# A change to a kernel

A Trainium2 kernel in Tile for eight cores. Each change is traced through the code before it is run; then its result is given, and at the end why.

## The inputs

From the reference program:

~~~python
D_MODEL = 1024
BATCH = 1
SEQ = 2048
DEPTH = 1
CHUNK = 64
LRU_WIDTH = 512
LRU_HEADS = 8
LRU_HEAD_DIM = LRU_WIDTH // LRU_HEADS
LRU_CONV_WIDTH = 4
LRU_C = 8.0
GMLP_WIDTH = 512
GMLP_GROUPS = 4
GMLP_GROUP_DIM = GMLP_WIDTH // GMLP_GROUPS
GMLP_BLOCK = 128
MIX_WIDTH = LRU_WIDTH + GMLP_WIDTH
IN_COLS = 2 * LRU_WIDTH + 2 * GMLP_WIDTH
D_FF = 3 * D_MODEL
FFN_CONV_WIDTH = 3
N_MOD = 6
EPS = 1e-6
kernel_name = "hybrid_rglru_gmlp_convffn_block"
_first_inputs = setup_float32
_narrow_inputs = setup_float32
~~~

The reference program's inputs, by name, type and shape, before any split over the cores:

~~~text
x: bfloat16 [1, 2048, 1024]
c: bfloat16 [1, 1024]
w_ada: bfloat16 [1, 1024, 6144]
b_ada: bfloat16 [1, 6144]
g_mix_pre: bfloat16 [1, 1024]
g_mix_post: bfloat16 [1, 1024]
w_in: bfloat16 [1, 1024, 2048]
conv_w: bfloat16 [1, 4, 512]
conv_b: bfloat16 [1, 512]
w_rgate: bfloat16 [1, 8, 64, 64]
b_rgate: bfloat16 [1, 8, 64]
w_igate: bfloat16 [1, 8, 64, 64]
b_igate: bfloat16 [1, 8, 64]
lru_a: bfloat16 [1, 512]
v_norm_g: bfloat16 [1, 512]
v_norm_b: bfloat16 [1, 512]
w_spatial: bfloat16 [1, 4, 128, 128]
b_spatial: bfloat16 [1, 4, 128]
g_lru_out: bfloat16 [1, 512]
g_gmlp_out: bfloat16 [1, 512]
w_out: bfloat16 [1, 1024, 1024]
g_ffn_pre: bfloat16 [1, 1024]
g_ffn_post: bfloat16 [1, 1024]
w_up: bfloat16 [1, 1024, 6144]
ffn_conv_w: bfloat16 [1, 3, 6144]
ffn_conv_b: bfloat16 [1, 6144]
w_down: bfloat16 [1, 3072, 1024]
~~~

## The kernel

This version passes the check below.

~~~python
import contextlib
from concourse import bass, mybir
from concourse.libnrt import (
    TRN2_NUM_CORES_PER_NODE,
    PhysicalAddress,
    get_dma_mask_from_physical,
    logical_to_physical_core_id,
)
from concourse.masks import make_identity
AF = mybir.ActivationFunctionType
OP = mybir.AluOpType
F32 = mybir.dt.float32
BF = mybir.dt.bfloat16
AX = mybir.AxisListType
ET = mybir.EngineType
EPS = 1e-6
ALL8 = ("core_a", "core_b", "hbm")
EARLY = 9
def input_shard_spec():
    return {"c": (None, ALL8), "w_ada": (None, ALL8, None)}
def kernel(tc, ins, outs):
    nc = tc.nc
    ins = {k: v[:] for k, v in ins.items()}
    out = outs[0][:][0]
    x = ins["x"][0]
    groups = [list(range(8))]
    w_in, w_out, w_up, w_down = (ins[k][0] for k in ("w_in", "w_out", "w_up", "w_down"))
    w_ada = ins["w_ada"][0]
    sync_dep = mybir.DependencyInfo(mybir.DependencyClass.Sync, mybir.DependencyReason.DATA)
    with (
        tc.sbuf_pool(name="const", bufs=1) as cp,
        tc.sbuf_pool(name="ring", bufs=8) as wp,
        tc.sbuf_pool(name="work", bufs=2) as tp,
        tc.psum_pool(name="ps", bufs=8) as pp,
        contextlib.ExitStack() as stack,
        tc.manual_schedule(engines={ET.PE, ET.Activation, ET.DVE, ET.Pool, ET.SP}),
    ):
        mp = stack.enter_context(tc.sbuf_pool(name="mid", bufs=1))
        def ps(shape=(128, 512), dt=F32):
            return pp.tile(list(shape), dt, tag="ps", name="ps")
        def rows(ap):
            return ap.flatten().rearrange("(r p) -> r p", p=128)
        V, A, P, T = nc.vector, nc.scalar, nc.gpsimd, nc.tensor
        flight = []
        def stream(dst, src, after=None):
            d = nc.sync.dma_start(out=dst, in_=src)
            if len(flight) >= 3:
                tc.add_manual_dep(d.ins, flight[-3], sync_dep, reason="bounded queue")
            if after is not None:
                tc.add_manual_dep(d.ins, after, sync_dep, reason="after a send")
            flight.append(d.ins.name)
        def kmaj(w, c0, after=None, nm="wk"):
            t = wp.tile([128, 8, 512], BF, tag="w", name=nm)
            src = w[:, c0 : c0 + 512].rearrange("(k p) c -> p k c", p=128)
            stream(t[:, 0:4, :], src[:, 0:4, :])
            stream(t[:, 4:8, :], src[:, 4:8, :], after)
            return t
        def rmaj(w, r0, after=None, nm="wr"):
            t = wp.tile([128, 4, 1024], BF, tag="w", name=nm)
            src = w[r0 : r0 + 512, :].rearrange("(k p) c -> p k c", p=128)
            stream(t[:, 0:2, :], src[:, 0:2, :])
            stream(t[:, 2:4, :], src[:, 2:4, :], after)
            return t
        ones = cp.tile([128, 512], BF, name="ones")
        V.memset(ones[:], 1.0)
        xb = cp.tile([128, 2, 1024], BF, name="xb")
        xh = mp.tile([4, 1024], BF, name="xh")
        spid = nc.sync.partition_id()
        xq = mp.tile([128, 32], BF, name="xq")
        x_halo_rows = x[bass.ds((spid * 256 + 2044) % 2048, 4), :]
        nc.sync.dma_start(out=xb[:, 1, :], in_=x[bass.ds(spid * 256 + 128, 128), :])
        nc.sync.dma_start(out=xq[:], in_=x_halo_rows.rearrange("r (a b) -> (r a) b", b=32))
        nc.sync.dma_start(out=xb[:, 0, :], in_=x[bass.ds(spid * 256, 128), :])
        nc.sync.dma_start(out=xh[:], in_=x_halo_rows)
        c_t = cp.tile([128, 1], BF, name="c_t")
        A.dma_start(out=c_t[:], in_=ins["c"].rearrange("a p -> p a"))
        ada01 = mp.tile([128, 2048], BF, tag="m4a", name="ada01")
        A.dma_start(out=ada01[:, 0:1024], in_=w_ada[:, 0:1024])
        A.dma_start(out=ada01[:, 1024:2048], in_=w_ada[:, 1024:2048])
        la = cp.tile([128, 4], BF, name="la")
        A.dma_start(out=la[:], in_=ins["lru_a"][0].rearrange("(b p) -> p b", p=128))
        dum = cp.tile([128, 1], F32, name="dum")
        A.activation(dum[:], ones[:, 0:1], AF.Tanh)
        def rowset(names, eng, nm):
            n = sum(k for _, k in names)
            t = mp.tile([n, 128], BF, name=nm)
            off, pos = {}, 0
            for name, k in names:
                eng.dma_start(out=t[pos : pos + k, :], in_=rows(ins[name]))
                off[name] = pos
                pos += k
            return t, off
        pE, offE = rowset(
            [("b_ada", 48), ("g_mix_pre", 8), ("conv_w", 16), ("conv_b", 4), ("b_rgate", 4), ("b_igate", 4)], P, "pE"
        )
        parts, everys = [], []
        for i, n in enumerate((16, 8, 24)):
            parts.append(cp.tile([128, n], F32, name=f"part{i}"))
            everys.append(cp.tile([128, 8, n], F32, name=f"every{i}"))
        class Gather:
            def __init__(self, dst, name):
                self.dst = dst
                self.ctx = tc.collective(replica_groups=groups, shared_outs=[dst], sems=1, stream=name)
                self.cc = self.ctx.__enter__()
            def send(self, src):
                cc = self.cc
                (recv,) = cc.sems
                inc = cc.remote_dma_broadcast_einops(self.dst, src, remote_sem=recv, repeat="R p f -> S p R f")
                cc.wait_inc(recv, inc, acquire=[self.dst])
                self.ctx.__exit__(None, None, None)
        x_mod0 = Gather(everys[0][:], "mod0")
        ident = cp.tile([128, 128], BF, name="ident")
        make_identity(nc, ident[:])
        o128 = cp.tile([128, 128], BF, name="o128")
        P.memset(o128[:], 1.0 / 128)
        mhalf = cp.tile([128, 2], F32, name="mhalf")
        V.memset(mhalf[:], -0.5)
        mrow = cp.tile([128, 8], F32, name="mrow")
        V.memset(mrow[:], 1.0)
        V.memset(mrow[:, 0:1], 0.0)
        cA = cp.tile([128, 4, 9], F32, name="cA")
        cH = cp.tile([128, 4, 9], F32, name="cH")
        V.memset(cA[:], 0.0)
        V.memset(cH[:], 0.0)
        hall = cp.tile([128, 9, 16], BF, name="hall")
        V.memset(hall[:, 0, :], 0.0)
        wg = []
        for nm in ("w_rgate", "w_igate"):
            t = cp.tile([128, 4, 128], BF, name="bd_" + nm)
            V.memset(t[:], 0.0)
            wg.append(t)
        blk = mp.tile([128, 4], F32, name="blk")
        V.memset(blk[:], 0.0)
        for r_ in range(4):
            V.memset(blk[r_ * 32 : r_ * 32 + 32, r_ : r_ + 1], 1.0)
        zeros = mp.tile([128, 256], F32, name="zeros")
        V.memset(zeros[:], 0.0)
        vpid = V.partition_id()
        maskrow = mp.tile([128, 259], BF, name="maskrow")
        V.memset(maskrow[:], 1.0)
        V.tensor_copy(out=maskrow[:, 0:3], in_=mrow[:, bass.ds(vpid, 1)].broadcast_to([128, 3]))
        def tiny(nm, n=1, p=128, bufs=2):
            return tp.tile([p, n], F32, tag=nm, name=nm, bufs=bufs)
        def pw(dst, src):
            n = src.shape[-1]
            P.tensor_tensor(out=dst, in0=src, in1=mhalf[: src.shape[0], 0:n], op=OP.pow)
        def keep_busy(n, w=512):
            pw_ = ps()
            for _ in range(n):
                T.matmul(pw_[:, 0:w], lhsT=ones[:, 0:128], rhs=ones[:, 0:w], start=True, stop=True)
        keep_busy(5)
        cth = cp.tile([128, 1], F32, name="cth")
        A.activation(cth[:], c_t[:], AF.Tanh, scale=0.5)
        chalf = cp.tile([128, 1], F32, name="chalf")
        V.tensor_scalar(out=chalf[:], in0=c_t[:], scalar1=0.5, scalar2=None, op0=OP.mult)
        cact = cp.tile([128, 1], BF, name="cact")
        V.scalar_tensor_tensor(out=cact[:], in0=cth[:], scalar=1.0, in1=chalf[:], op0=OP.add, op1=OP.mult)
        def mod_mm(pm, src, b0, b1):
            for b in range(b0, b1):
                T.matmul(pm[:, b : b + 1], lhsT=src[:, b * 128 : (b + 1) * 128], rhs=cact[:], start=True, stop=True)
        pm0 = ps((128, 16))
        mod_mm(pm0, ada01, 0, 8)
        keep_busy(3)
        mod_mm(pm0, ada01, 8, 16)
        keep_busy(1, 256)
        ab = cp.tile([128, 4], F32, name="ab")
        e = cp.tile([128, 4], F32, name="e")
        d = cp.tile([128, 4], F32, name="d")
        s = cp.tile([128, 4], F32, name="s")
        s2 = cp.tile([128, 4], F32, name="s2")
        acc = cp.tile([128, 4], F32, name="acc")
        relu = cp.tile([128, 4], F32, name="relu")
        sp2 = cp.tile([128, 4], F32, name="sp2")
        spm4 = cp.tile([128, 4], F32, name="spm4")
        def softplus():
            yield V.tensor_scalar(out=d[:], in0=e[:], scalar1=2.0, scalar2=None, op0=OP.add)
            yield V.reciprocal(out=d[:], in_=d[:])
            yield V.tensor_tensor(out=s[:], in0=e[:], in1=d[:], op=OP.mult)
            yield V.tensor_tensor(out=s2[:], in0=s[:], in1=s[:], op=OP.mult)
            yield V.tensor_scalar(out=acc[:], in0=s2[:], scalar1=1.0 / 13, scalar2=None, op0=OP.mult)
            for kk in (11, 9, 7, 5, 3):
                yield V.scalar_tensor_tensor(
                    out=acc[:], in0=acc[:], scalar=1.0 / kk, in1=s2[:], op0=OP.add, op1=OP.mult
                )
            yield V.scalar_tensor_tensor(out=acc[:], in0=acc[:], scalar=1.0, in1=s[:], op0=OP.add, op1=OP.mult)
            yield V.scalar_tensor_tensor(
                out=sp2[:], in0=acc[:], scalar=4.0, in1=relu[:], op0=OP.mult, op1=OP.add
            )
            yield V.tensor_scalar(out=spm4[:], in0=sp2[:], scalar1=-2.0, scalar2=None, op0=OP.mult)
        soft = softplus()
        def step(n):
            for _ in range(n):
                next(soft, None)
        xn = mp.tile([128, 2, 1024], BF, tag="m4b", name="xn")
        scr = tp.tile([128, 1024], BF, tag="scq", name="scq")
        xhs = mp.tile([4, 1024], BF, name="xhs")
        xhq = mp.tile([128, 32], BF, name="xhq")
        sah, sch, rh = tiny("sah"), tiny("sch"), tiny("rh")
        sums = {t: (tiny("sa"), tiny("sb"), tiny("sc"), tiny("r")) for t in (1, 0)}
        rx = {}
        def stat_a(t):
            sa, sb, sc, r = sums[t]
            A.activation(scr[:, 0:512], xb[:, t, 0:512], AF.Square, accum_out=sa[:])
            V.scalar_tensor_tensor(
                out=scr[:, 512:1024], in0=xb[:, t, 512:1024], scalar=1.0, in1=xb[:, t, 512:1024],
                op0=OP.mult, op1=OP.mult, accum_out=sb[:],
            )
        def stat_b(t):
            sa, sb, sc, r = sums[t]
            V.tensor_scalar(out=sc[:], in0=sb[:], scalar1=sa[:], scalar2=1024 * EPS, op0=OP.add, op1=OP.add)
            pw(r[:], sc[:])
            rx[t] = r
        def xnorm(t):
            V.tensor_scalar(
                out=xn[:, t, :], in0=xb[:, t, :], scalar1=rx[t][:], scalar2=32.0, op0=OP.mult, op1=OP.mult
            )
        stat_a(1)
        A.activation(xhq[:], xq[:], AF.Square, accum_out=sah[:])
        pxh = ps((4, 1))
        T.matmul(pxh[:], lhsT=blk[:], rhs=sah[:], start=True, stop=True)
        keep_busy(3)
        stat_b(1)
        p0_copy = V.tensor_copy(out=parts[0][:], in_=pm0[:, 0:16]).ins.name
        V.tensor_scalar(out=sch[0:4], in0=pxh[:], scalar1=1024 * EPS, scalar2=None, op0=OP.add)
        pw(rh[0:4], sch[0:4])
        x_mod0.send(parts[0][:])
        x_mod1 = Gather(everys[1][:], "mod1")
        stat_a(0)
        A.activation(ab[:], la[:], AF.Abs)
        A.activation(e[:], ab[:], AF.Exp, scale=-1.0)
        xnorm(1)
        stat_b(0)
        V.tensor_scalar(out=xhs[:], in0=xh[:], scalar1=rh[0:4], scalar2=32.0, op0=OP.mult, op1=OP.mult)
        step(2)
        xnorm(0)
        cE = cp.tile([128, 84], F32, name="cE")
        ptE = ps((128, 84), BF)
        banks = [ps((128, 3, 260), BF) for _ in range(3)]
        def bank(k, lo, hi):
            return banks[k // 3][:, k % 3, lo:hi]
        def transp(t):
            for k in range(8):
                T.transpose(bank(k, 4 + t * 128, 132 + t * 128), xn[:, t, k * 128 : (k + 1) * 128], ident[:])
        T.transpose(ptE[:], pE[:], ident[0:84, 0:84])
        A.copy(cE[:], ptE[:])
        transp(1)
        for k in range(8):
            T.transpose(bank(k, 0, 4), xhs[:, k * 128 : (k + 1) * 128], ident[0:4, 0:4])
        sh1 = cp.tile([128, 16], F32, name="sh1")
        V.tensor_reduce(out=sh1[:], in_=everys[0][:].rearrange("p r f -> p f r"), axis=AX.X, op=OP.add)
        def colE(name, i=0, n=1):
            return cE[:, offE[name] + i : offE[name] + i + n]
        transp(0)
        dconv = mp.tile([128, 4, 4, 128], BF, name="dconv")
        def diag(b, eng):
            for k in range(4):
                w = colE("conv_w", 4 * k + b)
                if eng is V or eng is None and k > 1:
                    V.tensor_scalar(out=dconv[:, b, k, :], in0=ident[:], scalar1=w, scalar2=None, op0=OP.mult)
                else:
                    A.activation(dconv[:, b, k, :], ident[:], AF.Copy, scale=w)
        S1 = cp.tile([128, 8], F32, name="S1")
        step(1)
        V.tensor_tensor(out=sh1[:], in0=sh1[:], in1=colE("b_ada", 0, 16), op=OP.add)
        step(1)
        V.scalar_tensor_tensor(
            out=S1[:], in0=sh1[:, 8:16], scalar=1.0, in1=colE("g_mix_pre", 0, 8), op0=OP.add, op1=OP.mult
        )
        step(1)
        V.tensor_scalar(out=relu[:], in0=la[:], scalar1=-2.0, scalar2=0.0, op0=OP.mult, op1=OP.max)
        hT = mp.tile([128, 8, 288], BF, name="hT")
        def modulate(eng, dst, src, k, S, sh):
            if eng is V:
                V.tensor_scalar(
                    out=dst, in0=src, scalar1=S[:, k : k + 1], scalar2=sh[:, k : k + 1], op0=OP.mult, op1=OP.add
                )
            else:
                A.activation(dst, src, AF.Identity, scale=S[:, k : k + 1], bias=sh[:, k : k + 1])
        KORD = (0, 3, 1, 2, 4, 5, 6, 7)
        for k in KORD:
            modulate(A if k // 3 == 1 else V, hT[:, k, 28:288], bank(k, 0, 260), k, S1, sh1)
            step(k // 3 != 1)
        diag(0, A)
        diag(1, None)
        diag(2, A)
        win = {}
        t = wp.tile([128, 8, 512], BF, tag="w", name="win0")
        src0 = w_in[:, 0:512].rearrange("(k p) c -> p k c", p=128)
        stream(t[:, 0:4, :], src0[:, 0:4, :])
        stream(t[:, 4:6, :], src0[:, 4:6, :], p0_copy)
        stream(t[:, 6:8, :], src0[:, 6:8, :])
        win[0] = t
        for i, nm in enumerate(("w_rgate", "w_igate")):
            wv = ins[nm][0].rearrange("(b two) i j -> two i b j", two=2)
            for h in range(2):
                nc.sync.dma_start(out=wg[i][h * 64 : h * 64 + 64, :, h * 64 : h * 64 + 64], in_=wv[h])
        ada2 = mp.tile([128, 1024], BF, name="ada2")
        stream(ada2[:], w_ada[:, 2048:3072])
        win[3] = kmaj(w_in, 1536, None, "win3")
        win[2] = kmaj(w_in, 1024, None, "win2")
        win[1] = kmaj(w_in, 512, None, "win1")
        wout = {}
        wout[0] = rmaj(w_out, 0, None, "wout0")
        wsp = mp.tile([128, 4, 128], BF, name="wsp")
        P.dma_start(out=wsp[:], in_=ins["w_spatial"][0].rearrange("g i j -> i g j"))
        vnb = mp.tile([128, 512], BF, name="vnb")
        P.dma_start(out=vnb[:], in_=ins["v_norm_b"].broadcast_to([128, 512]))
        bsp = mp.tile([128, 512], BF, name="bsp")
        P.dma_start(out=bsp[:], in_=ins["b_spatial"].rearrange("a g i -> a (g i)").broadcast_to([128, 512]))
        pL, offL = rowset(
            [("g_mix_post", 8), ("g_ffn_pre", 8), ("g_ffn_post", 8), ("g_lru_out", 4), ("g_gmlp_out", 4),
             ("v_norm_g", 4)], P, "pL",
        )
        pb = mp.tile([96, 128], BF, name="pb")
        pc = mp.tile([96, 128], BF, name="pc")
        fcw = rows(ins["ffn_conv_w"])
        P.dma_start(out=pb[:], in_=fcw[0:96, :])
        P.dma_start(out=pc[0:48, :], in_=fcw[96:144, :])
        P.dma_start(out=pc[48:96, :], in_=rows(ins["ffn_conv_b"]))
        av = mp.tile([128, 4, 256], F32, name="av")
        qv = mp.tile([128, 4, 256], F32, name="qv")
        hl = mp.tile([128, 4, 256], F32, name="hl")
        Ac = mp.tile([128, 4, 256], F32, name="Ac")
        carry = cp.tile([128, 2, 4], F32, name="carry")
        pz, zbs, pxs, xcbs, pgs, tis = {}, {}, {}, {}, {}, {}
        def z_mm(b, lo=0, hi=8):
            if lo == 0:
                pz[b] = ps((128, 259))
            for k in KORD[lo:hi]:
                T.matmul(
                    pz[b][:], lhsT=win[0][:, k, b * 128 : (b + 1) * 128], rhs=hT[:, k, 29:288],
                    start=(k == 0), stop=(k == 7),
                )
        def z_out(b):
            zbs[b] = tp.tile([128, 259], BF, tag="zb", name="zb", bufs=3)
            V.tensor_tensor(out=zbs[b][:], in0=pz[b][:], in1=maskrow[:], op=OP.mult)
        def conv_mm(b):
            pxs[b] = ps((128, 256))
            for k in range(4):
                T.matmul(
                    pxs[b][:], lhsT=dconv[:, b, k, :], rhs=zbs[b][:, k : k + 256], start=(k == 0), stop=(k == 3)
                )
        def conv_out(b):
            xcbs[b] = tp.tile([128, 256], BF, tag="xcb", name="xcb", bufs=4)
            V.tensor_scalar(out=xcbs[b][:], in0=pxs[b][:], scalar1=colE("conv_b", b), scalar2=None, op0=OP.add)
        def bias_mm(b):
            pgs[b] = ps((128, 2, 256))
            row = offE["b_rgate"] + b
            T.matmul(
                pgs[b][:], lhsT=pE[:], rhs=ident[0:84, row : row + 5 : 4].unsqueeze(2).broadcast_to([84, 2, 256]),
                start=True, stop=False,
            )
        def gates_mm(b, biased=False):
            if not biased:
                bias_mm(b)
            for i in range(2):
                T.matmul(pgs[b][:, i, :], lhsT=wg[i][:, b, :], rhs=xcbs[b][:], start=False, stop=(i == 1))
        def gate_act(b):
            tri = tp.tile([128, 2, 256], F32, tag="tri", name="tri")
            A.activation(tri[:], pgs[b][:], AF.Tanh, scale=0.5)
            A.activation(av[:, b, :], tri[:, 0, :], AF.Exp, scale=spm4[:, b : b + 1], bias=spm4[:, b : b + 1])
            A.activation(qv[:, b, :], tri[:, 0, :], AF.Tanh, scale=sp2[:, b : b + 1], bias=sp2[:, b : b + 1])
            tis[b] = tri
        def gate_in(b):
            ti = tis[b][:, 1, :]
            P.tensor_tensor(out=ti, in0=ti, in1=xcbs[b][:], op=OP.mult)
            P.tensor_tensor(out=hl[:, b, :], in0=ti, in1=xcbs[b][:], op=OP.add)
        def gate_vec(b):
            V.scalar_tensor_tensor(
                out=hl[:, b, :], in0=av[:, b, :], scalar=1.0, in1=hl[:, b, :], op0=OP.add, op1=OP.mult
            )
        def decay_scan(b):
            V.tensor_tensor_scan(
                out=Ac[:, b, :], data0=av[:, b, :], data1=zeros[:], initial=1.0, op0=OP.mult, op1=OP.add
            )
        uT = mp.tile([128, 2, 4, 128], BF, name="uT")
        gT = mp.tile([128, 2, 4, 128], BF, name="gT")
        vn = mp.tile([128, 2, 512], BF, name="vn")
        pv, pu, pg = {}, {}, {}
        def v_mm(t, k0=0, k1=8):
            if k0 == 0:
                pv[t] = ps()
            for k in range(k0, k1):
                T.matmul(
                    pv[t][:], lhsT=hT[:, k, 32 + t * 128 : 160 + t * 128], rhs=win[3][:, k, :],
                    start=(k == 0), stop=(k == 7),
                )
        def c_mm(dst, t, w, b0=0, b1=4):
            if b0 == 0:
                dst[t] = ps((128, 4, 128))
            for b in range(b0, b1):
                for k in range(8):
                    T.matmul(
                        dst[t][:, b, :], lhsT=w[:, k, b * 128 : (b + 1) * 128],
                        rhs=hT[:, k, 32 + t * 128 : 160 + t * 128], start=(k == 0), stop=(k == 7),
                    )
        def colL(name, i=0, n=1):
            return cL[:, offL[name] + i : offL[name] + i + n]
        wsT = mp.tile([128, 4, 128], BF, name="wsT")
        Tb = mp.tile([128, 4, 128], F32, name="Tb")
        cL = cp.tile([128, 36], F32, name="cL")
        fcol = cp.tile([128, 192], F32, name="fcol")
        call = cp.tile([128, 8, 8], F32, name="call")
        gcs = {}
        def mod_cols(i, b0, n, name):
            m = cp.tile([128, n], F32, name=name)
            V.tensor_reduce(out=m[:], in_=everys[i][:].rearrange("p r f -> p f r"), axis=AX.X, op=OP.add)
            V.tensor_tensor(out=m[:], in0=m[:], in1=colE("b_ada", b0, n), op=OP.add)
            return m
        def gate_cols(nm, m):
            gcs[nm] = cp.tile([128, 8], BF, name="gc" + nm)
            V.scalar_tensor_tensor(
                out=gcs[nm][:], in0=m, scalar=32.0, in1=colL(nm, 0, 8), op0=OP.mult, op1=OP.mult
            )
        pGs = {}
        def gate_rows_copy(G):
            for half in range(2):
                A.copy(G[:, half * 512 : (half + 1) * 512], pGs[half][:])
        def gate_rows_mm(nm):
            for half in range(2):
                pG = pGs[half] = ps()
                for k in range(4):
                    kk = half * 4 + k
                    T.matmul(
                        pG[:, k * 128 : (k + 1) * 128], lhsT=gcs[nm][:, kk : kk + 1].broadcast_to([128, 128]),
                        rhs=ident[:], start=True, stop=True,
                    )
        for k in range(8):
            z_mm(0, k, k + 1)
            z_mm(1, k, k + 1)
        z_out(0)
        z_mm(2, 0, 4)
        z_out(1)
        conv_mm(0)
        conv_mm(1)
        step(20)
        conv_out(0)
        bias_mm(0)
        conv_out(1)
        diag(3, V)
        gates_mm(0, True)
        gate_act(0)
        z_mm(2, 4, 8)
        gate_in(0)
        gates_mm(1)
        gate_act(1)
        z_out(2)
        z_mm(3, 0, 4)
        conv_mm(2)
        z_mm(3, 4, 8)
        conv_out(2)
        z_out(3)
        decay_scan(0)
        bias_mm(2)
        gates_mm(2, True)
        gate_in(1)
        gate_act(2)
        conv_mm(3)
        conv_out(3)
        pm1 = ps((128, 8))
        mod_mm(pm1, ada2, 0, 8)
        V.tensor_copy(out=parts[1][:], in_=pm1[:, 0:8])
        x_mod1.send(parts[1][:])
        x_carry = Gather(call[:], "carry")
        bias_mm(3)
        v_mm(1, 0, 1)
        gates_mm(3, True)
        gate_act(3)
        gate_in(2)
        gate_in(3)
        v_mm(1, 1, 8)
        ptA = ps((128, 740), BF)
        T.transpose(ptA[:, 0:36], pL[:], ident[0:36, 0:36])
        T.transpose(ptA[:, 36:132], pb[:], ident[0:96, 0:96])
        T.transpose(ptA[:, 132:228], pc[:], ident[0:96, 0:96])
        for g in range(4):
            T.transpose(ptA[:, 228 + g * 128 : 356 + g * 128], wsp[:, g, :], ident[:])
        gate_vec(0)
        decay_scan(1)
        gate_vec(1)
        decay_scan(2)
        gate_vec(2)
        decay_scan(3)
        gate_vec(3)
        V.tensor_copy(out=carry[:, 0, :], in_=Ac[:, :, 255])
        V.tensor_copy(out=cL[:], in_=ptA[:, 0:36])
        for b0, b1 in ((0, 1), (1, 2), (2, 4)):
            A.activation(qv[:, b0:b1, :], qv[:, b0:b1, :], AF.Sqrt, scale=0.25)
        A.copy(wsT[:].rearrange("p a b -> p (a b)"), ptA[:, 228:740])
        A.copy(fcol[:], ptA[:, 36:228])
        c_mm(pu, 1, win[2])
        def bx(b):
            (P if b > 1 else V).tensor_tensor(out=hl[:, b, :], in0=hl[:, b, :], in1=qv[:, b, :], op=OP.mult)
        def state_scan(b):
            V.tensor_tensor_scan(
                out=hl[:, b, :], data0=av[:, b, :], data1=hl[:, b, :], initial=0.0, op0=OP.mult, op1=OP.add
            )
        md1 = mod_cols(1, 16, 8, "md1")
        gate_cols("g_mix_post", md1[:])
        bx(2)
        bx(3)
        bx(0)
        bx(1)
        P.memset(wsT[64:128, :, 0:64], 0.0)
        for b in range(4):
            state_scan(b)
        h_copy = V.tensor_copy(out=carry[:, 1, :], in_=hl[:, :, 255]).ins.name
        c_mm(pg, 1, win[1])
        pT = ps((128, 4, 128))
        T.matmul(
            pT[:].rearrange("p g i -> p (g i)"), lhsT=o128[:], rhs=bsp[:], start=True, stop=False
        )
        for g in range(4):
            T.matmul(
                pT[:, g, :], lhsT=vnb[:, g * 128 : (g + 1) * 128], rhs=wsT[:, g, :], start=False, stop=(g == 3),
            )
        v_mm(0)
        gv, mv, rvs = {}, {}, {}
        def v_gelu(t):
            gv[t] = tp.tile([128, 512], F32, tag="gv", name="gv")
            A.activation(gv[t][:], pv[t][:], AF.Gelu_apprx_tanh)
        def v_stats(t):
            st = tp.tile([128, 6], F32, tag="st", name="st")
            V.bn_stats(out=st[:], in_=gv[t][:])
            yield
            mv[t] = tp.tile([128, 2], F32, tag="mv", name="mv")
            V.bn_aggr(out=mv[t][:], in_=st[:])
            yield
            ve = tiny("ve")
            V.tensor_scalar(out=ve[:], in0=mv[t][:, 1:2], scalar1=EPS, scalar2=None, op0=OP.add)
            rvs[t] = tiny("rv")
            pw(rvs[t][:], ve[:])
            yield
        def v_norm(t):
            V.tensor_scalar(
                out=vn[:, t, :], in0=gv[t][:], scalar1=mv[t][:, 0:1], scalar2=rvs[t][:], op0=OP.subtract, op1=OP.mult
            )
        yb = mp.tile([128, 8, 2, 128], BF, tag="m4b", name="yb")
        ysq = mp.tile([128, 8, 2, 128], BF, tag="m4a", name="ysq")
        hin = cp.tile([128, 4], F32, name="hin")
        sms = {}
        def gmlp_mm(t):
            sms[t] = ps((128, 4, 128))
            for g in range(4):
                T.matmul(
                    sms[t][:, g, :], lhsT=vn[:, t, g * 128 : (g + 1) * 128], rhs=wsT[:, g, :], start=True, stop=True
                )
        def gmlp(t):
            sm = tp.tile([128, 4, 128], BF, tag="h", name="sm")
            for g in range(4):
                V.scalar_tensor_tensor(
                    out=sm[:, g, :], in0=sms[t][:, g, :], scalar=colL("v_norm_g", g), in1=Tb[:, g, :],
                    op0=OP.mult, op1=OP.add,
                )
                if g == 1:
                    yield
            yield
            V.tensor_tensor(out=yb[:, 4:8, t, :], in0=sm[:], in1=uT[:, t], op=OP.mult)
            A.activation(ysq[:, 4:8, t, :], yb[:, 4:8, t, :], AF.Square)
            yield
        def lru_out(t):
            h = tp.tile([128, 4, 128], BF, tag="h", name="h")
            for b in range(4):
                V.scalar_tensor_tensor(
                    out=h[:, b, :], in0=Ac[:, b, t * 128 : t * 128 + 128], scalar=hin[:, b : b + 1],
                    in1=hl[:, b, t * 128 : t * 128 + 128], op0=OP.mult, op1=OP.add,
                )
                if b == 2:
                    yield
            yield
            (V, P)[t == 0].tensor_tensor(out=yb[:, 0:4, t, :], in0=h[:], in1=gT[:, t], op=OP.mult)
            A.activation(ysq[:, 0:4, t, :], yb[:, 0:4, t, :], AF.Square)
            yield
        x_carry.send(carry[:].rearrange("p a b -> p (a b)"))
        x_mod2 = Gather(everys[2][:], "mod2")
        wout[1] = wp.tile([128, 4, 1024], BF, tag="w", name="wout1")
        src1 = w_out[512:1024, :].rearrange("(k p) c -> p k c", p=128)
        stream(wout[1][:, 0:1, :], src1[:, 0:1, :])
        stream(wout[1][:, 1:2, :], src1[:, 1:2, :], h_copy)
        stream(wout[1][:, 2:4, :], src1[:, 2:4, :])
        ada35 = wp.tile([128, 3072], BF, tag="w", name="ada35")
        stream(ada35[:], w_ada[:, 3072:6144])
        wup = {}
        for j in range(6):
            for q in range(2):
                wup[j, q] = kmaj(w_up, q * 3072 + j * 512, None, "wup")
        wdn = [rmaj(w_down, j * 512, None, "wdn") for j in range(6)]
        def row_scale(eng, part, b):
            g = colL(("g_lru_out", "g_gmlp_out")[part], b)
            if eng is P:
                P.tensor_tensor(
                    out=wout[part][:, b, :], in0=wout[part][:, b, :], in1=g.broadcast_to([128, 1024]), op=OP.mult
                )
            elif eng is V:
                V.tensor_scalar(out=wout[part][:, b, :], in0=wout[part][:, b, :], scalar1=g, scalar2=None, op0=OP.mult)
            else:
                A.activation(wout[part][:, b, :], wout[part][:, b, :], AF.Copy, scale=g)
        v_gelu(1)
        list(v_stats(1))
        row_scale(A, 0, 0)
        A.activation(gT[:, 1], pg[1][:], AF.Gelu_apprx_tanh)
        A.copy(Tb[:], pT[:])
        row_scale(P, 0, 3)
        row_scale(P, 1, 3)
        row_scale(A, 0, 1)
        row_scale(A, 0, 2)
        A.activation(uT[:, 1], pu[1][:], AF.Gelu_apprx_tanh)
        G1 = cp.tile([128, 1024], BF, name="G1")
        cS = cp.tile([128, 4, 9], F32, name="cS")
        V.tensor_copy(out=cA[:, :, 1:9], in_=call[:, :, 0:4].rearrange("p r b -> p b r"))
        V.tensor_copy(out=cH[:, :, 1:9], in_=call[:, :, 4:8].rearrange("p r b -> p b r"))
        def fl(t):
            return t[:].rearrange("p b r -> p (b r)")
        V.tensor_tensor_scan(out=fl(cS), data0=fl(cA), data1=fl(cH), initial=0.0, op0=OP.mult, op1=OP.add)
        V.tensor_copy(out=hin[:].unsqueeze(2), in_=cS[:, :, bass.ds(vpid, 1)])
        v_norm(1)
        list(lru_out(1))
        x2 = cp.tile([128, 2, 1024], F32, name="x2")
        xn2 = cp.tile([128, 2, 1024], BF, name="xn2")
        h2T = cp.tile([128, 8, 288], BF, name="h2T")
        wo = {}
        def wo_mm(t, part):
            if t not in wo:
                wo[t] = (ps((128, 2)), {})
            pss, banks_ = wo[t]
            def stat():
                for b in range(4):
                    T.matmul(
                        pss[:, part : part + 1], lhsT=ysq[:, part * 4 + b, t, :], rhs=ones[:, 0:1],
                        start=(b == 0), stop=(b == 3),
                    )
            if part == 1:
                stat()
            for half in range(2):
                p_ = ps()
                for b in range(4):
                    T.matmul(
                        p_[:], lhsT=yb[:, part * 4 + b, t, :],
                        rhs=wout[part][:, b, half * 512 : half * 512 + 512], start=(b == 0), stop=(b == 3),
                    )
                banks_[part, half] = p_
                if half == 0 and part == 0:
                    stat()
        H = (slice(0, 512), slice(512, 1024))
        dgs = {}
        def wo_norm(t, G, p0, p1):
            pss, banks_ = wo[t]
            yo = tp.tile([128, 1024], BF, tag="yob", name="yo")
            yq = tp.tile([128, 1024], BF, tag="yq", name="yq")
            ss = tiny("ss", 2)
            rys = {}
            def ry_of(part):
                ssy, rys[part] = tiny(f"ssy{part}"), tiny(f"ry{part}")
                V.tensor_scalar(
                    out=ssy[:], in0=pss[:, part : part + 1], scalar1=1.0 / 512, scalar2=EPS, op0=OP.mult, op1=OP.add
                )
                pw(rys[part][:], ssy[:])
            ry_of(p0)
            yield
            for half in range(2):
                A.activation(yo[:, H[half]], banks_[p0, half][:], AF.Copy, scale=rys[p0][:])
            yield
            ry_of(p1)
            yield
            for half in range(2):
                V.scalar_tensor_tensor(
                    out=yo[:, H[half]], in0=banks_[p1, half][:], scalar=rys[p1][:], in1=yo[:, H[half]],
                    op0=OP.mult, op1=OP.add,
                )
            yield
            for half in range(2):
                sc_ = tp.tile([128, 512], BF, tag="sc_", name="sc_")
                if half == 0:
                    A.activation(sc_[:], yo[:, H[half]], AF.Square, accum_out=ss[:, half : half + 1])
                else:
                    V.scalar_tensor_tensor(
                        out=sc_[:], in0=yo[:, H[half]], scalar=1.0, in1=yo[:, H[half]], op0=OP.mult, op1=OP.mult,
                        accum_out=ss[:, half : half + 1],
                    )
            yield
            s1, ro = tiny("s1"), tiny("ro")
            V.tensor_scalar(
                out=s1[:], in0=ss[:, 0:1], scalar1=ss[:, 1:2], scalar2=1024 * EPS, op0=OP.add, op1=OP.add
            )
            pw(ro[:], s1[:])
            for half in range(2):
                V.tensor_tensor(out=yq[:, H[half]], in0=yo[:, H[half]], in1=G[:, H[half]], op=OP.mult)
            yield
            ss3 = tiny("ss3", 2)
            scq = tp.tile([128, 1024], BF, tag="scq", name="scq")
            for half in range(2):
                V.scalar_tensor_tensor(
                    out=x2[:, t, H[half]], in0=yq[:, H[half]], scalar=ro[:], in1=xb[:, t, H[half]],
                    op0=OP.mult, op1=OP.add,
                )
            yield
            for half in range(2):
                if half == 0:
                    A.activation(scq[:, H[half]], x2[:, t, H[half]], AF.Square, accum_out=ss3[:, half : half + 1])
                else:
                    V.scalar_tensor_tensor(
                        out=scq[:, H[half]], in0=x2[:, t, H[half]], scalar=1.0, in1=x2[:, t, H[half]],
                        op0=OP.mult, op1=OP.mult, accum_out=ss3[:, half : half + 1],
                    )
            yield
            s3, r2 = tiny("s3"), tiny("r2")
            V.tensor_scalar(
                out=s3[:], in0=ss3[:, 0:1], scalar1=ss3[:, 1:2], scalar2=1024 * EPS, op0=OP.add, op1=OP.add
            )
            pw(r2[:], s3[:])
            for half in range(2):
                A.copy(xn2[:, t, H[half]], x2[:, t, H[half]])
            yield
            dgs[t] = tp.tile([128, 128], BF, tag="dg", name="dg")
            V.tensor_scalar(
                out=dgs[t][:], in0=ident[:], scalar1=r2[:], scalar2=32.0, op0=OP.mult, op1=OP.mult
            )
            yield
        def h2(t):
            for half in range(2):
                bank_ = ps((128, 4, 128))
                for k in range(4):
                    kk = half * 4 + k
                    T.matmul(
                        bank_[:, k, :], lhsT=xn2[:, t, kk * 128 : (kk + 1) * 128], rhs=dgs[t][:], start=True, stop=True
                    )
                for k in range(4):
                    kk = half * 4 + k
                    modulate((V, A)[half], h2T[:, kk, 32 + t * 128 : 160 + t * 128], bank_[:, k, :], kk, S2, sh2)
        gmlp_mm(1)
        gate_rows_mm("g_mix_post")
        c_mm(pg, 0, win[1], 0, 1)
        wo_mm(1, 0)
        n1 = wo_norm(1, G1, 0, 1)
        gm1 = gmlp(1)
        next(gm1)
        next(gm1)
        row_scale(V, 1, 0)
        v_gelu(0)
        next(gm1)
        next(n1)
        row_scale(V, 1, 1)
        row_scale(V, 1, 2)
        next(n1)
        wo_mm(1, 1)
        next(n1)
        lru0 = lru_out(0)
        next(lru0)
        next(lru0)
        gate_rows_copy(G1)
        pm2 = ps((128, 24))
        mod_mm(pm2, ada35, 0, 24)
        c_mm(pg, 0, win[1], 1, 4)
        next(n1)
        V.tensor_copy(out=parts[2][:], in_=pm2[:, 0:24])
        x_mod2.send(parts[2][:])
        x_halo = Gather(hall[:, 1:9, :], "halo")
        c_mm(pu, 0, win[2])
        next(n1)
        next(n1)
        A.activation(gT[:, 0], pg[0][:], AF.Gelu_apprx_tanh)
        next(n1)
        next(n1)
        next(lru0, None)
        next(n1)
        st0 = v_stats(0)
        next(st0)
        next(st0)
        next(st0)
        A.activation(uT[:, 0], pu[0][:], AF.Gelu_apprx_tanh)
        wo_mm(0, 0)
        md = mod_cols(2, 24, 24, "md")
        S2 = cp.tile([128, 8], F32, name="S2")
        V.scalar_tensor_tensor(
            out=S2[:], in0=md[:, 8:16], scalar=1.0, in1=colL("g_ffn_pre", 0, 8), op0=OP.add, op1=OP.mult
        )
        sh2 = md[:, 0:8]
        next(n1)
        v_norm(0)
        h2(1)
        gmlp_mm(0)
        gm0 = gmlp(0)
        list(gm0)
        hs_ = cp.tile([128, 8, 2], BF, name="hs_")
        V.tensor_copy(out=hs_[:], in_=h2T[:, :, 286:288])
        x_halo.send(hs_[:].rearrange("p a b -> p (a b)"))
        n0 = wo_norm(0, G1, 0, 1)
        next(n0)
        act = cp.tile([128, 24, 256], BF, name="act")
        ub = cp.tile([128, EARLY, 2, 258], BF, name="ub")
        def up_mm(f, q, c0, n):
            pf = ps((128, n))
            for k in (0, 4, 1, 5, 2, 6, 3, 7):
                T.matmul(
                    pf[:], lhsT=wup[f // 4, q][:, k, (f % 4) * 128 : (f % 4 + 1) * 128],
                    rhs=h2T[:, k, 30 + c0 : 30 + c0 + n], start=(k == 0), stop=(k == 7),
                )
            return pf
        def up_keep(f, c0, n):
            for q in range(2):
                pf = up_mm(f, q, c0, n)
                A.copy(ub[:, f, q, c0 : c0 + n], pf[:])
        def taps(f, srcs, own=None, rest=False):
            halves = []
            for q in range(2):
                fb = q * 24 + f
                u = srcs[q]
                cv = own[q] if own else tp.tile([128, 256], F32, tag=f"cv{q}", name="cv")
                A.activation(
                    cv[:], u[:, 2:258], AF.Identity, scale=fcol[:, 96 + fb : 97 + fb],
                    bias=fcol[:, 144 + fb : 145 + fb],
                )
                co = own[2 + q] if own else tp.tile([128, 256], BF, tag=f"co{q}", name="co")
                def tap(eng, dst, j):
                    w = fcol[:, j * 48 + fb : j * 48 + fb + 1]
                    if eng is V:
                        V.scalar_tensor_tensor(
                            out=dst[:], in0=u[:, j : j + 256], scalar=w, in1=cv[:], op0=OP.mult, op1=OP.add
                        )
                    else:
                        pr = own[5 + j]
                        P.tensor_tensor(out=pr[:], in0=u[:, j : j + 256], in1=w.broadcast_to([128, 256]), op=OP.mult)
                        P.tensor_tensor(out=dst[:], in0=pr[:], in1=cv[:], op=OP.add)
                eng = P if own and q and not rest else V
                tap(eng, cv, 1)
                tap(eng, co, 0)
                halves.append(co)
            def finish():
                ge = own[4] if own else tp.tile([128, 256], BF, tag="ge", name="ge")
                A.activation(ge[:], halves[0][:], AF.Gelu_apprx_tanh)
                (V if rest else P).tensor_tensor(out=act[:, f, :], in0=ge[:], in1=halves[1][:], op=OP.mult)
            return finish
        for f in range(EARLY):
            up_keep(f, 130, 128)
            if f != 1:
                next(n0, None)
            if f == 1:
                wo_mm(0, 1)
            if f == 2:
                next(n0)
                next(n0)
                gate_cols("g_ffn_post", md[:, 16:24])
            if f == EARLY - 2:
                for _ in n0:
                    pass
                h2(0)
                V.tensor_copy(
                    out=h2T[:, :, 30:32],
                    in_=hall[:, bass.ds(vpid, 1), :].rearrange("p r (k c) -> p (r k) c", k=8),
                )
        for f in range(EARLY):
            up_keep(f, 0, 130)
        stack.close()
        lp = stack.enter_context(tc.sbuf_pool(name="late", bufs=1, reuse_waits="tile"))
        PIECES = [[(0, 512), (512, 512)], [(0, 256), (256, 256), (512, 512)]]
        near, mid, far = (0, 1), (3, 4, 5), (2, 6)
        GROUPS = [[(p_, w) for p_ in range(len(PIECES[t])) for w in (near, mid, far)] for t in range(2)]
        GROUPS[1][-1:] = [(2, (2,)), (2, (6,))]
        gats = [
            [lp.tile([128, len(w), PIECES[t][p_][1]], BF, name=f"gat{t}_{k}") for k, (p_, w) in enumerate(GROUPS[t])]
            for t in range(2)
        ]
        fos = [
            [lp.tile([128, n], BF, name=f"fo{t}_{p_}") for p_, (_, n) in enumerate(PIECES[t])] for t in range(2)
        ]
        G2 = lp.tile([128, 1024], BF, name="G2")
        yof = [lp.tile([128, 1024], F32, name=f"yof{t}") for t in range(2)]
        gate_rows_mm("g_ffn_post")
        gate_rows_copy(G2)
        own_ = [lp.tile([128, 256], d_, name=f"own{i}") for i, d_ in enumerate((F32, F32, BF, BF, BF, F32, F32))]
        pend = None
        kept = list(range(EARLY))
        for i, f in enumerate(range(EARLY, 24)):
            todo = [taps(f, [up_mm(f, q, 0, 258) for q in range(2)])]
            if kept and i % 2 == 0 and i < 11:
                g = kept.pop(0)
                todo.append(taps(g, [ub[:, g, q, :] for q in range(2)], own_))
            for p_ in pend or ():
                p_()
            pend = todo
        for p_ in pend:
            p_()
        def kept_rest():
            for g in kept:
                taps(g, [ub[:, g, q, :] for q in range(2)], own_, True)()
            sq_ = tiny("sq_")
            A.activation(sq_[:], G2[:, 0:1], AF.Square)
            A.activation(sq_[:], sq_[:], AF.Sqrt)
        chunks = [(0, 512), (512, 384), (896, 128)]
        FORD = list(range(EARLY, 24)) + list(range(EARLY))
        LATE = 24 - EARLY
        def down(t):
            pd = [ps((128, n)) for _, n in chunks]
            def mm(i, fs):
                c0, n = chunks[i]
                for f in fs:
                    T.matmul(
                        pd[i][:], lhsT=act[:, f, t * 128 : t * 128 + 128], rhs=wdn[f // 4][:, f % 4, c0 : c0 + n],
                        start=(f == FORD[0]), stop=(f == FORD[-1]),
                    )
            if t == 0:
                for f in FORD[:LATE]:
                    for i in range(3):
                        mm(i, [f])
                kept_rest()
                for f in FORD[LATE:]:
                    for i in range(3):
                        mm(i, [f])
            else:
                for i in range(3):
                    mm(i, FORD)
            return pd
        def final(t, pd, send=None):
            yo = yof[t]
            ss = tiny("ssf", 3)
            for i, (c0, n) in enumerate(chunks):
                sc_ = tp.tile([128, 512], BF, tag="sc_", name="sc_")
                A.activation(sc_[:, 0:n], pd[i][:], AF.Square, accum_out=ss[:, i : i + 1])
                V.tensor_tensor(out=yo[:, c0 : c0 + n], in0=pd[i][:], in1=G2[:, c0 : c0 + n], op=OP.mult)
                if i == 1:
                    sab = tiny("sab")
                    V.tensor_scalar(
                        out=sab[:], in0=ss[:, 0:1], scalar1=ss[:, 1:2], scalar2=1024 * EPS, op0=OP.add, op1=OP.add
                    )
            s1, ro = tiny("s1"), tiny("ro")
            A.activation(s1[:], ss[:, 2:3], AF.Sqrt, bias=sab[:])
            V.reciprocal(out=ro[:], in_=s1[:])
            for p_, (c0, n) in enumerate(PIECES[t]):
                V.scalar_tensor_tensor(
                    out=fos[t][p_][:], in0=yo[:, c0 : c0 + n], scalar=ro[:], in1=x2[:, t, c0 : c0 + n],
                    op0=OP.mult, op1=OP.add,
                )
        def open_gather(t):
            ctx = tc.collective(
                replica_groups=groups, shared_outs=[g_[:] for g_ in gats[t]], sems=len(GROUPS[t]), stream=f"gather{t}"
            )
            return ctx, ctx.__enter__()
        def gather(t, ctx, cc):
            ov = out.rearrange("(r t p) d -> t p r d", r=8, p=128)[t]
            queues = (nc.sync, nc.sync, nc.sync) if t == 0 else (nc.sync, nc.scalar, nc.gpsimd)
            for arm in tc.SwitchCoreId([ET.Pool, ET.SP, ET.Activation][: 2 + t], n=512):
                rank = arm.logical % 8
                if rank == 0:
                    for p_, (c0, n) in enumerate(PIECES[t]):
                        queues[2].dma_start(out=ov[:, 0, c0 : c0 + n], in_=fos[t][p_][:])
                    cc.wait_entry_barrier(synchronizes=[g_[:] for g_ in gats[t]])
                    for (p_, who), g_, sem in zip(GROUPS[t], gats[t], cc.sems):
                        c0, n = PIECES[t][p_]
                        cc.wait_inc(sem, 8 * len(who), acquire=[g_[:]])
                        d_ = 4 if who == far else 1
                        for j, m in ((0, len(who)),):
                            r0 = who[j] + 1
                            queues[who != near].dma_start(
                                out=ov[:, r0 : r0 + (m - 1) * d_ + 1 : d_, c0 : c0 + n], in_=g_[:, j : j + m, :]
                            )
                else:
                    phys0 = logical_to_physical_core_id(
                        (arm.logical - rank) % TRN2_NUM_CORES_PER_NODE, arm.node_id_4, trn_type="TRN2"
                    )
                    mask_ = get_dma_mask_from_physical(arm.pa.phys, phys0)
                    eng = [e_ for e_ in range(16) if mask_ >> e_ & 1]
                    assert len(eng) >= 8
                    pa0 = PhysicalAddress.from_phys(phys0, node_id=arm.node_id_4)
                    for k, (p_, who) in enumerate(GROUPS[t]):
                        if rank - 1 in who:
                            cc.remote_dma(
                                gats[t][k][:, who.index(rank - 1), :], fos[t][p_][:], remote_sem=cc.sems[k],
                                pid=pa0.pnc, routing_id=pa0.rid, dma_engine_mask=sum(1 << e_ for e_ in eng[:8]),
                            )
            ctx.__exit__(None, None, None)
        for t in range(2):
            opened = open_gather(t)
            pd = down(t)
            final(t, pd)
            gather(t, *opened)
~~~

## The check

Each version is built for the chip and then run in the instruction-level simulator with its race detector on. The run must end, and the outputs must be finite and agree with the reference within bounds. A version can fail by a data race, a semaphore race, a deadlock, NaN or inf, wrong values, a read of memory that it has not written, or a refusal by the build. The simulator fills memory that was never written with NaN and refuses most reads of bytes that still belong to an earlier tile. Tile gives a tile its slot at its first write; tiles of one tag take their slots in the order in which the code first writes them, while other ready work may be reordered; a deadlock over slots is found when the kernel is built. The race detector takes semaphore waits and drains, with what follows from them, as order. Queue order serves between TensorE's matmuls and transposes, except in the row-tile case below; on another engine it does not order a compute instruction's write after an earlier compute instruction's read, whatever the distance. It also counts as data races, when nothing orders them, two engines on one PSUM bank and 32-partition quadrant, reads included; two matmuls from different row tiles of one tiling mode into one bank and quadrant; and two Pool instructions in which different Q7 cores both read or both write the same 16 partitions, the cores being counted from each operand's start partition. A wait on an engine's compute instruction covers its earlier compute instructions. Most reads of SBUF or PSUM bytes last written under another tensor's name are refused, padding included.

## Change 1, to the kernel above

~~~diff
--- before.py
+++ after.py
@@ -316,7 +316,6 @@
         fcw = rows(ins["ffn_conv_w"])
         P.dma_start(out=pb[:], in_=fcw[0:96, :])
         P.dma_start(out=pc[0:48, :], in_=fcw[96:144, :])
-        P.dma_start(out=pc[48:96, :], in_=rows(ins["ffn_conv_b"]))
         av = mp.tile([128, 4, 256], F32, name="av")
         qv = mp.tile([128, 4, 256], F32, name="qv")
         hl = mp.tile([128, 4, 256], F32, name="hl")
@@ -356,7 +355,7 @@
             for i in range(2):
                 T.matmul(pgs[b][:, i, :], lhsT=wg[i][:, b, :], rhs=xcbs[b][:], start=False, stop=(i == 1))
         def gate_act(b):
-            tri = tp.tile([128, 2, 256], F32, tag="tri", name="tri")
+            tri = tp.tile([128, 2, 256], F32, tag="tri", name="tri", bufs=3)
             A.activation(tri[:], pgs[b][:], AF.Tanh, scale=0.5)
             A.activation(av[:, b, :], tri[:, 0, :], AF.Exp, scale=spm4[:, b : b + 1], bias=spm4[:, b : b + 1])
             A.activation(qv[:, b, :], tri[:, 0, :], AF.Tanh, scale=sp2[:, b : b + 1], bias=sp2[:, b : b + 1])
@@ -442,6 +441,7 @@
         gate_act(0)
         z_mm(2, 4, 8)
         gate_in(0)
+        P.dma_start(out=pc[48:96, :], in_=rows(ins["ffn_conv_b"]))
         gates_mm(1)
         gate_act(1)
         z_out(2)
@@ -763,12 +763,6 @@
         next(n1)
         next(lru0, None)
         next(n1)
-        st0 = v_stats(0)
-        next(st0)
-        next(st0)
-        next(st0)
-        A.activation(uT[:, 0], pu[0][:], AF.Gelu_apprx_tanh)
-        wo_mm(0, 0)
         md = mod_cols(2, 24, 24, "md")
         S2 = cp.tile([128, 8], F32, name="S2")
         V.scalar_tensor_tensor(
@@ -776,16 +770,16 @@
         )
         sh2 = md[:, 0:8]
         next(n1)
+        wo_mm(0, 0)
+        st0 = v_stats(0)
+        next(st0)
+        next(st0)
+        next(st0)
+        h2(1)
+        A.activation(uT[:, 0], pu[0][:], AF.Gelu_apprx_tanh)
         v_norm(0)
-        h2(1)
-        gmlp_mm(0)
         gm0 = gmlp(0)
-        list(gm0)
-        hs_ = cp.tile([128, 8, 2], BF, name="hs_")
-        V.tensor_copy(out=hs_[:], in_=h2T[:, :, 286:288])
-        x_halo.send(hs_[:].rearrange("p a b -> p (a b)"))
         n0 = wo_norm(0, G1, 0, 1)
-        next(n0)
         act = cp.tile([128, 24, 256], BF, name="act")
         ub = cp.tile([128, EARLY, 2, 258], BF, name="ub")
         def up_mm(f, q, c0, n):
@@ -831,15 +825,27 @@
                 (V if rest else P).tensor_tensor(out=act[:, f, :], in0=ge[:], in1=halves[1][:], op=OP.mult)
             return finish
         for f in range(EARLY):
-            up_keep(f, 130, 128)
-            if f != 1:
-                next(n0, None)
-            if f == 1:
-                wo_mm(0, 1)
             if f == 2:
                 next(n0)
+                wo_mm(0, 1)
                 next(n0)
+                next(n0)
+                next(n0)
+            if f == 3:
                 gate_cols("g_ffn_post", md[:, 16:24])
+                next(n0)
+            if f == 4:
+                next(n0)
+                next(n0)
+                next(n0)
+            up_keep(f, 130, 128)
+            if f == 0:
+                gmlp_mm(0)
+                list(gm0)
+                next(n0)
+                hs_ = cp.tile([128, 8, 2], BF, name="hs_")
+                V.tensor_copy(out=hs_[:], in_=h2T[:, :, 286:288])
+                x_halo.send(hs_[:].rearrange("p a b -> p (a b)"))
             if f == EARLY - 2:
                 for _ in n0:
                     pass
~~~

### Trace

1. The diff, hunk by hunk.
 - Hunk 1: the Pool DMA into `pc[48:96, :]` leaves the late-load block.
 - Hunk 2: tag `tri` in pool `work` goes from 2 to 3 slots of [128,2,256] F32.
 - Hunk 3: that DMA is reissued after `gate_in(0)`.
 - Hunk 4: `st0`, the `uT[:, 0]` gelu and `wo_mm(0, 0)` leave their place before `md`.
 - Hunk 5: after the last `next(n1)` the order is `wo_mm(0, 0)`, `st0`, `h2(1)`, `uT[:, 0]`, `v_norm(0)`; `gmlp_mm(0)`, `list(gm0)`, `hs_`, the halo send and the first `next(n0)` leave.
 - Hunk 6: those go behind `up_keep(0,130,128)`, `wo_mm(0, 1)` goes to the head of f=2, and the steps of `n0` are redistributed over f=0, 2, 3, 4 and 7.

2. `pc`. Rows 0..47 come from `fcw[96:144]`, rows 48..95 from `rows(ins["ffn_conv_b"])`, 6144/128 = 48 rows. The reader is `T.transpose(ptA[:, 132:228], pc[:], ident[0:96, 0:96])`, coded after `x_mod1.send`. The moved DMA stands after `gate_in(0)`, well ahead of that. Is any row read unwritten? No: all 96 rows are written under the name `pc` before the transpose, and Tile adds the DMA wait. The DMA needs nothing of Pool's neighbouring multiplies, and writes a `mid` tile with no previous owner. The bias data reach `fcol[:, 144:192]` unchanged.

3. `tri` slots. Allocations are b=0,1,2,3. With 3 slots only b=3 waits, for b=0's last reader, `gate_in(0)` on Pool, coded before `gate_act(1)`. Order cannot close a cycle. Space needs bytes, because 2048 B per partition is added.

4. SBUF sum per partition, each tile padded to 32 B.
 - `ring`: 8 × 8192 = 65536.
 - `work`: 22 tiny tags and `st`, `mv` at 64 each = 1536; `scq` 4096; `zb` 3×544 = 1632; `xcb` 2048; `tri` 6144; `gv` 4096; `h` 2048; `yob` and `yq` 8192; `sc_` 2048; `dg` 512; `cv0/1` 4096; `co0/1` 2048; `ge` 1024. Sum 39520.
 - `const`: the larger ones are `act` 12288, `ub` 9312, `x2` 8192, `h2T` 4608, `xb` and `xn2` 8192, `G1` 2048, `wg` 2048, `everys` 1536, `ones` 1024, `fcol` 768; the small ones add 3200. Sum 53216.
 - `mid`: `av,qv,hl,Ac` 16384; `hT` 4608; `m4a,m4b,dconv` 12288; `uT,gT,vn,Tb` 8192; `xh,xhs,ada2` 6144; `wsp,vnb,bsp,wsT,zeros` 5120; `maskrow` 544; `pE,pL,pb,pc` 1024; `xq,xhq,blk` 160. Sum 54464.
 - Total 212736. The Trainium skill's SBUF page gives 224 KiB active less 16 KiB of descriptor scratch, about 208 KiB = 212992. It fits with 256 B over. `late` is 28672 + 4096 + 2048 + 8192 + 5632 = 48640, below the `mid` it replaces. Any unseen reservation above 256 B would sink it; no printed line shows one, so this stays a residual risk.

5. Step count of `n1`. `wo_norm` yields ten times. Before hunk 4 the calls are #1 to #9, and the `next(n1)` after `sh2` is #10, which creates `dgs[1]`. `h2(1)` reads `dgs[1]`, `xn2[:,1]` (#9), `S2` and `sh2`, all written earlier in code. Closed.

6. `wo_mm(0, 0)` reads `yb[:,0:4,0]` and `ysq[:,0:4,0]`, written in the third step of `lru0`, before `md`. It creates `wo[0]`, so `n0`'s first step finds it. `st0` reads `gv[0]`, written by `v_gelu(0)` earlier; `v_norm(0)` reads `rvs[0]` after its Pool pow.

7. Step count of `n0`. f=0: #1 (`ry` for part 0, needs `pss` column 0). f=2: #2 (`yo` from `banks_[0, half]`), `wo_mm(0, 1)`, #3, #4 (reads `banks_[1, half]`), #5. f=3: #6. f=4: #7, #8, #9. f=7: the loop runs #10, `dgs[0]`, then `h2(0)`. Is any part-1 bank read before it exists? No, #3 and #4 follow `wo_mm(0, 1)`. That matmul reads `yb[:,4:8,0]` and `ysq[:,4:8,0]`, completed by `list(gm0)` at f=0. `sms[0]` is created by `gmlp_mm(0)` just before.

8. First `up_keep`. `up_mm(0, q, 130, 128)` reads `h2T` columns 160..287, exactly the `160 : 288` that `h2(1)` writes for t=1. `hs_` reads columns 286:288, also written. The halo column pair 30:32 is still written at f=7, before the `up_keep(f, 0, 130)` loop.

9. PSUM slots, 8. On PE the order is `pu[0]`, a00, `pss0`, a01, h2 b0, b1, up0 q0, q1: eight live at worst if `pu[0]` lingers. `sms[0]` is the ninth. Can it fail to get a bank? b0 is freed by V's modulates and b1 by A's, ahead in those streams; then A frees `pu[0]` through `uT[:, 0]`, then the up0 copies. None needs `sms[0]`. At up1, `pss0`, a00 and a01 are held, leaving five banks in circulation. At f=2, A's `yo` copies free a00 and a01, needing only Pool's `ry0`. `pss0` lives until #3; a strict modulo-8 rotation would make up1 wait for `pss0`, but the earlier order also had up1 as the ninth tile after `pss0`, before `wo_mm(0, 1)`, so slots come from the free set.

10. Cross-engine order.
 - A: xn2 copies, h2(1) modulates, `uT`, up0 copies, gm0 Square, up1 copies, `yo` copies, #5 Square, up2 copies.
 - V: bn, h2(1) modulates, `v_norm(0)`, gm0, ry0, `hs_`, then #3 to #5.
 - PE: wo(0,0), h2(1), up0, gmlp(0), up1, wo(0,1), up2.
 - Does any wait point backwards? `gmlp_mm(0)` needs `v_norm(0)`, which needs only gelu statistics. `wo_mm(0, 1)` needs A's Square, behind up0 copies, which need PE up0, earlier. A's #5 Square needs V's combine, which needs `wo_mm(0, 1)`, ahead of up2 on PE. Everything points forward.

11. PSUM bank sharing. V reads `pss[:, 0:1]` at f=0 and PE writes column 1 at f=2; Tile orders same-bank access, and the start flag clears bits only, as the Trainium skill's PSUM page states, so column 0 data remain. Other tiles own whole banks.

12. Halo collective. `x_halo` is opened after `x_mod2.send` as before; its one send and wait move later by one up group and `n0` #1. Nothing between depends on `hall`, whose first dynamic read is at f=7, after `wait_inc(..., acquire=[self.dst])`. All cores run the same order. `md` now precedes `st0` on V, but waits only for mod2 sends already coded on every core. Moving `gate_cols("g_ffn_post")` to f=3 still precedes `gate_rows_mm`. Tag `h` keeps its first-write order: `lru0`, then gm0's `sm`.

13. Weighing. No ordering, coverage or slot fault follows from the printed lines. The riskiest new access is the up0 read of `h2T[:, k, 160:288]` ahead of the gmlp work, closed by `h2(1)` writing `32 + t * 128 : 160 + t * 128` for t=1 before it. The tightest constant is the 256 B of SBUF left. The forecast is a pass, with refusal for space as the main alternative.

Verdict before the run: it passes the check (chance of passing: 80 in 100).

### Result

The version passed the check.

## Why change 1 passed

A near version was refused by the build:

~~~text
ValueError: Not enough space for pool "mid" with 53.1875 kb per partition, max_allocated=0 in MemoryType.SB. There was 51.28125 kb per partition left
Pool allocated at kernel.py:45
~~~

From that version to this one:

~~~diff
--- before.py
+++ after.py
@@ -356,5 +356,5 @@
                 T.matmul(pgs[b][:, i, :], lhsT=wg[i][:, b, :], rhs=xcbs[b][:], start=False, stop=(i == 1))
         def gate_act(b):
-            tri = tp.tile([128, 2, 256], F32, tag="tri", name="tri", bufs=4)
+            tri = tp.tile([128, 2, 256], F32, tag="tri", name="tri", bufs=3)
             A.activation(tri[:], pgs[b][:], AF.Tanh, scale=0.5)
             A.activation(av[:, b, :], tri[:, 0, :], AF.Exp, scale=spm4[:, b : b + 1], bias=spm4[:, b : b + 1])
~~~

It holds mainly on SBUF space. The place that could most easily break is `tri = tp.tile([128, 2, 256], F32, tag="tri", name="tri", bufs=3)`.

One slot is 2×256×4 = 2048 B per partition. The near version differs only in `bufs=4`. Its message says that pool "mid" needs 53.1875 kb, that is 54464 B, while 51.28125 kb, 52512 B, were left: short by 1952 B. Going back to three slots returns 2048 B, so 54560 B are left and 96 B remain spare. The rule comes from the message: the pools open together must fit in one partition, and "mid" must fit beside "const", "ring" and "work".

Three slots are enough for order as well. Only `gate_act(3)` reuses a slot, and the last use of block 0's slot is in `gate_in(0)`, which is coded long before it.

The rearranged block stays sound because each producer still precedes its reader. `h2(1)` follows the `next(n1)` that makes `dgs[1]`, and it writes columns 160 to 287 of `h2T` before `up_keep(f, 130, 128)` reads them. `list(gm0)` precedes `wo_mm(0, 1)`, which precedes the steps of `n0` that read its banks. The moved load of `pc[48:96, :]` still precedes the transpose of `pc`.

On a chip. No chip run of this version is shown, and a pass in the simulator leaves that open.

The trace in hindsight. The forecast was right. Step 4 decided it: its 54464 B for "mid" equals the message's 53.1875 kb exactly.

Its "It fits with 256 B over" is false, as is step 13's "256 B of SBUF left". The message plus one returned 2048 B slot gives 54560 − 54464 = 96 B. Step 4's 65536, 39520 and 53216 recount from the printed tiles, so 160 B are taken by something its sum did not contain; the printed lines do not show what.

Step 4's doubt about an unseen reservation is settled: it exists and stays under 256 B. Step 9's free set of slots follows from the earlier order, which passes although the second `up1` tile is there too the ninth counted from `pss0` itself (the eighth after it, not the ninth as step 9 words it) and comes before `wo_mm(0, 1)`; the pass settles that the changed kernel also builds without a slot deadlock.

To carry over. When a change adds a slot to a tag in a nearly full SBUF, add every pool open at the same time in padded bytes, and treat a margin of a few hundred bytes as unproved, since reservations not printed in the kernel can consume part of it.
